# Reordering the cross-tile decay product, its exponential and the mask products across PE, ACT and DVE in the SSD group loop

A Trainium2 kernel in raw Bass, reviewed for correctness before it was run.

## The reference

~~~python
import math
import jax, jax.numpy as jnp
from jax import lax
import numpy as np
D_MODEL = 1024
BATCH = 1
SEQ = 256
DEPTH = 2
CHUNK = 64
N_MIXERS = 3
ROPE_THETA = 500000.0
EPS = 1e-6
NEG = -1e30
SWA_HEADS = 16
SWA_KV_HEADS = 2
SWA_HEAD_DIM = 64
SWA_WINDOW = 128
SWA_WINDOW_CHUNKS = SWA_WINDOW // CHUNK
SWA_ROT_DIM = SWA_HEAD_DIM // 4
SWA_QKV_DIM = (SWA_HEADS + 2 * SWA_KV_HEADS) * SWA_HEAD_DIM
SSM_D_INNER = 2 * D_MODEL
SSM_HEAD_DIM = 64
SSM_HEADS = SSM_D_INNER // SSM_HEAD_DIM
SSM_GROUPS = 8
SSM_STATE = 128
SSM_CONV = 4
SSM_BLOCK = CHUNK
SSM_CONV_DIM = SSM_D_INNER + 2 * SSM_GROUPS * SSM_STATE
SSM_IN_DIM = SSM_D_INNER + SSM_CONV_DIM + SSM_HEADS
MLA_HEADS = 16
MLA_Q_RANK = 768
MLA_KV_RANK = 256
MLA_NOPE_DIM = 64
MLA_ROPE_DIM = 32
MLA_V_DIM = 64
MLA_Q_BLOCK = 128
MLA_DOWN_DIM = MLA_Q_RANK + MLA_KV_RANK + MLA_ROPE_DIM
D_FF = 3584
N_EXPERTS = 8
TOP_K = 2
kernel_name = 'hybrid_swa_ssd_mla_moe_trunk'
def rmsnorm(x, g):
    xf = x.astype(jnp.float32)
    y = xf * lax.rsqrt(jnp.mean(xf * xf, axis=-1, keepdims=True) + EPS)
    return (y * g.astype(jnp.float32)).astype(x.dtype)
def rope_tables(positions, rot_dim):
    inv_freq = ROPE_THETA ** (-jnp.arange(0, rot_dim, 2, dtype=jnp.float32) / rot_dim)
    ang = positions.astype(jnp.float32)[..., None] * inv_freq
    return jnp.cos(ang), jnp.sin(ang)
def _apply_rope(t, cos, sin):
    tf = t.astype(jnp.float32)
    t1, t2 = jnp.split(tf, 2, axis=-1)
    c = cos[:, :, None, :]
    s = sin[:, :, None, :]
    return jnp.concatenate([t1 * c - t2 * s, t2 * c + t1 * s], axis=-1).astype(t.dtype)
def _partial_rope(t, cos, sin):
    return jnp.concatenate([_apply_rope(t[..., :SWA_ROT_DIM], cos, sin), t[..., SWA_ROT_DIM:]], axis=-1)
def _band_chunks(t, n_back):
    n_chunks = t.shape[1]
    tp = jnp.pad(t, [(0, 0), (n_back, 0)] + [(0, 0)] * (t.ndim - 2))
    return jnp.concatenate([tp[:, j:j + n_chunks] for j in range(n_back + 1)], axis=2)
def swa_sink_attention(h, cos, sin, w_qkv, b_qkv, sinks, w_o):
    bsz, seq, _ = h.shape
    n_chunks = seq // CHUNK
    grp = SWA_HEADS // SWA_KV_HEADS
    n_back = SWA_WINDOW_CHUNKS - 1
    qkv = h @ w_qkv + b_qkv
    q, k, v = jnp.split(qkv, [SWA_HEADS * SWA_HEAD_DIM, (SWA_HEADS + SWA_KV_HEADS) * SWA_HEAD_DIM], axis=-1)
    q = _partial_rope(q.reshape(bsz, seq, SWA_HEADS, SWA_HEAD_DIM), cos, sin)
    k = _partial_rope(k.reshape(bsz, seq, SWA_KV_HEADS, SWA_HEAD_DIM), cos, sin)
    q = q.reshape(bsz, n_chunks, CHUNK, SWA_KV_HEADS, grp, SWA_HEAD_DIM)
    k = _band_chunks(k.reshape(bsz, n_chunks, CHUNK, SWA_KV_HEADS, SWA_HEAD_DIM), n_back)
    v = _band_chunks(v.reshape(bsz, n_chunks, CHUNK, SWA_KV_HEADS, SWA_HEAD_DIM), n_back)
    s = jnp.einsum('bcqkgd,bcskd->bckgqs', q, k, preferred_element_type=jnp.float32) * (SWA_HEAD_DIM ** -0.5)
    key_chunk = jnp.arange(n_chunks)[:, None] - n_back + jnp.arange(n_back + 1)[None, :]
    valid = jnp.repeat(key_chunk >= 0, CHUNK, axis=1)
    s = jnp.where(valid[None, :, None, None, None, :], s, NEG)
    sink = sinks.astype(jnp.float32).reshape(1, 1, SWA_KV_HEADS, grp, 1, 1)
    m = jnp.maximum(jnp.max(s, axis=-1, keepdims=True), sink)
    p = jnp.exp(s - m)
    p = p / (jnp.sum(p, axis=-1, keepdims=True) + jnp.exp(sink - m))
    o = jnp.einsum('bckgqs,bcskd->bcqkgd', p.astype(v.dtype), v)
    return o.reshape(bsz, seq, SWA_HEADS * SWA_HEAD_DIM) @ w_o
def _causal_dwconv(u, w, b):
    y = lax.conv_general_dilated(u, w[:, None, :].astype(u.dtype), window_strides=(1,), padding=[(SSM_CONV - 1, 0)], dimension_numbers=('NWC', 'WIO', 'NWC'), feature_group_count=u.shape[-1])
    return y + b
def _ssd_scan(x, dt, a, bm, cm):
    bsz, seq, grp, rep, hp = x.shape
    n_chunks = seq // SSM_BLOCK
    blk = SSM_BLOCK
    def to_chunks(t):
        return jnp.moveaxis(t.reshape(bsz, n_chunks, blk, *t.shape[2:]), 1, 0)
    causal = jnp.tril(jnp.ones((blk, blk), dtype=bool))
    def step(state, inp):
        xk, dtk, bk, ck = inp
        xf = xk.astype(jnp.float32)
        bf = bk.astype(jnp.float32)
        cf = ck.astype(jnp.float32)
        acum = jnp.cumsum(dtk * a, axis=1)
        seg = acum[:, :, None] - acum[:, None, :]
        decay = jnp.exp(jnp.where(causal[None, :, :, None, None], seg, -jnp.inf))
        cb = jnp.einsum('btgn,bsgn->btsg', cf, bf)
        xdt = xf * dtk[..., None]
        y_diag = jnp.einsum('btsgr,bsgrp->btgrp', cb[..., None] * decay, xdt)
        y_off = jnp.einsum('btgn,bgrpn->btgrp', cf, state) * jnp.exp(acum)[..., None]
        last = acum[:, -1]
        w_s = jnp.exp(last[:, None] - acum)
        new_state = state * jnp.exp(last)[..., None, None] + jnp.einsum('bsgn,bsgr,bsgrp->bgrpn', bf, w_s, xdt)
        return new_state, (y_diag + y_off).astype(xk.dtype)
    state0 = jnp.zeros((bsz, grp, rep, hp, bm.shape[-1]), jnp.float32)
    _, y = lax.scan(step, state0, (to_chunks(x), to_chunks(dt), to_chunks(bm), to_chunks(cm)))
    return jnp.moveaxis(y, 0, 1).reshape(x.shape)
def mamba2_ssd(h, w_in, conv_w, conv_b, dt_bias, a_log, d_skip, norm_g, w_out):
    bsz, seq, _ = h.shape
    rep = SSM_HEADS // SSM_GROUPS
    zxbcdt = h @ w_in
    z, xbc, dt = jnp.split(zxbcdt, [SSM_D_INNER, SSM_D_INNER + SSM_CONV_DIM], axis=-1)
    xbc = jax.nn.silu(_causal_dwconv(xbc, conv_w, conv_b))
    xs, bm, cm = jnp.split(xbc, [SSM_D_INNER, SSM_D_INNER + SSM_GROUPS * SSM_STATE], axis=-1)
    xs = xs.reshape(bsz, seq, SSM_GROUPS, rep, SSM_HEAD_DIM)
    bm = bm.reshape(bsz, seq, SSM_GROUPS, SSM_STATE)
    cm = cm.reshape(bsz, seq, SSM_GROUPS, SSM_STATE)
    dt = jax.nn.softplus(dt.astype(jnp.float32) + dt_bias.astype(jnp.float32)).reshape(bsz, seq, SSM_GROUPS, rep)
    a = -jnp.exp(a_log.astype(jnp.float32)).reshape(SSM_GROUPS, rep)
    y = _ssd_scan(xs, dt, a, bm, cm)
    y = y + xs * d_skip.reshape(SSM_GROUPS, rep)[..., None].astype(xs.dtype)
    y = y.reshape(bsz, seq, SSM_D_INNER)
    y = rmsnorm(y * jax.nn.silu(z), norm_g)
    return y @ w_out
def mla_attention(h, cos, sin, w_down, q_norm, kv_norm, w_uq, w_ukv, w_o):
    bsz, seq, _ = h.shape
    lat = h @ w_down
    c_q, c_kv, k_rope = jnp.split(lat, [MLA_Q_RANK, MLA_Q_RANK + MLA_KV_RANK], axis=-1)
    q = (rmsnorm(c_q, q_norm) @ w_uq).reshape(bsz, seq, MLA_HEADS, MLA_NOPE_DIM + MLA_ROPE_DIM)
    q_nope, q_rope = jnp.split(q, [MLA_NOPE_DIM], axis=-1)
    q_rope = _apply_rope(q_rope, cos, sin)
    kv = (rmsnorm(c_kv, kv_norm) @ w_ukv).reshape(bsz, seq, MLA_HEADS, MLA_NOPE_DIM + MLA_V_DIM)
    k_nope, v = jnp.split(kv, [MLA_NOPE_DIM], axis=-1)
    k_rope = _apply_rope(k_rope[:, :, None, :], cos, sin)[:, :, 0, :]
    scale = (MLA_NOPE_DIM + MLA_ROPE_DIM) ** -0.5
    n_blocks = seq // MLA_Q_BLOCK
    key_chunk = jnp.arange(seq) // CHUNK
    def to_blocks(t):
        return jnp.moveaxis(t.reshape(bsz, n_blocks, MLA_Q_BLOCK, *t.shape[2:]), 1, 0)
    def attend(args):
        qn, qr, idx = args
        q_chunk = (idx * MLA_Q_BLOCK + jnp.arange(MLA_Q_BLOCK)) // CHUNK
        s = (jnp.einsum('bqhd,bkhd->bhqk', qn, k_nope, preferred_element_type=jnp.float32) + jnp.einsum('bqhr,bkr->bhqk', qr, k_rope, preferred_element_type=jnp.float32)) * scale
        s = jnp.where(key_chunk[None, :] <= q_chunk[:, None], s, NEG)
        p = jax.nn.softmax(s, axis=-1)
        return jnp.einsum('bhqk,bkhd->bqhd', p.astype(v.dtype), v)
    o = lax.map(attend, (to_blocks(q_nope), to_blocks(q_rope), jnp.arange(n_blocks)))
    o = jnp.moveaxis(o, 0, 1).reshape(bsz, seq, MLA_HEADS * MLA_V_DIM)
    return o @ w_o
def swiglu(h, w_gu, w_down):
    g, u = jnp.split(h @ w_gu, 2, axis=-1)
    return (jax.nn.silu(g) * u) @ w_down
def moe_swiglu(h, w_router, w_gu, w_down):
    logits = (h @ w_router).astype(jnp.float32)
    top_v, top_i = lax.top_k(logits, TOP_K)
    gates = jax.nn.softmax(top_v, axis=-1)
    combine = jnp.sum(jax.nn.one_hot(top_i, N_EXPERTS, dtype=jnp.float32) * gates[..., None], axis=-2)
    combine = combine.astype(h.dtype)
    out = jnp.zeros_like(h)
    for e in range(N_EXPERTS):
        out = out + combine[..., e:e + 1] * swiglu(h, w_gu[e], w_down[e])
    return out
def setup_inputs(seed: int = 0) -> dict:
    key = jax.random.key(seed)
    ks = iter(jax.random.split(key, 48))
    def nrm(shape, fan_in):
        return jax.random.normal(next(ks), shape, jnp.float32) * (fan_in ** -0.5)
    def gain(shape):
        return 1.0 + 0.02 * jax.random.normal(next(ks), shape, jnp.float32)
    def small(shape, scale):
        return scale * jax.random.normal(next(ks), shape, jnp.float32)
    n_a = len(range(0, DEPTH, N_MIXERS))
    n_b = len(range(1, DEPTH, N_MIXERS))
    n_c = len(range(2, DEPTH, N_MIXERS))
    n_dense = len(range(0, DEPTH, 2))
    n_moe = len(range(1, DEPTH, 2))
    x = jax.random.normal(next(ks), (BATCH, SEQ, D_MODEL), jnp.float32)
    offset = jax.random.randint(next(ks), (BATCH, 1), 0, 1 << 16, dtype=jnp.int32)
    positions = offset + jnp.arange(SEQ, dtype=jnp.int32)[None, :]
    dt0 = jnp.exp(jax.random.uniform(next(ks), (n_b, SSM_HEADS), jnp.float32, minval=math.log(1e-3), maxval=math.log(1e-1)))
    ssm_dt_bias = dt0 + jnp.log(-jnp.expm1(-dt0))
    ssm_a_log = jnp.log(jax.random.uniform(next(ks), (n_b, SSM_HEADS), jnp.float32, minval=1.0, maxval=16.0))
    return {
        'x': x,
        'positions': positions,
        'ln_mix': gain((DEPTH, D_MODEL)),
        'ln_ffn': gain((DEPTH, D_MODEL)),
        'ln_final': gain((D_MODEL,)),
        'swa_w_qkv': nrm((n_a, D_MODEL, SWA_QKV_DIM), D_MODEL),
        'swa_b_qkv': small((n_a, SWA_QKV_DIM), 0.01),
        'swa_sinks': small((n_a, SWA_HEADS), 0.5),
        'swa_w_o': nrm((n_a, SWA_HEADS * SWA_HEAD_DIM, D_MODEL), SWA_HEADS * SWA_HEAD_DIM),
        'ssm_w_in': nrm((n_b, D_MODEL, SSM_IN_DIM), D_MODEL),
        'ssm_conv_w': nrm((n_b, SSM_CONV, SSM_CONV_DIM), SSM_CONV),
        'ssm_conv_b': small((n_b, SSM_CONV_DIM), 0.01),
        'ssm_dt_bias': ssm_dt_bias,
        'ssm_a_log': ssm_a_log,
        'ssm_d': gain((n_b, SSM_HEADS)),
        'ssm_norm': gain((n_b, SSM_D_INNER)),
        'ssm_w_out': nrm((n_b, SSM_D_INNER, D_MODEL), SSM_D_INNER),
        'mla_w_down': nrm((n_c, D_MODEL, MLA_DOWN_DIM), D_MODEL),
        'mla_q_norm': gain((n_c, MLA_Q_RANK)),
        'mla_kv_norm': gain((n_c, MLA_KV_RANK)),
        'mla_w_uq': nrm((n_c, MLA_Q_RANK, MLA_HEADS * (MLA_NOPE_DIM + MLA_ROPE_DIM)), MLA_Q_RANK),
        'mla_w_ukv': nrm((n_c, MLA_KV_RANK, MLA_HEADS * (MLA_NOPE_DIM + MLA_V_DIM)), MLA_KV_RANK),
        'mla_w_o': nrm((n_c, MLA_HEADS * MLA_V_DIM, D_MODEL), MLA_HEADS * MLA_V_DIM),
        'ffn_w_gu': nrm((n_dense, D_MODEL, 2 * D_FF), D_MODEL),
        'ffn_w_down': nrm((n_dense, D_FF, D_MODEL), D_FF),
        'moe_w_router': nrm((n_moe, D_MODEL, N_EXPERTS), D_MODEL),
        'moe_w_gu': nrm((n_moe, N_EXPERTS, D_MODEL, 2 * D_FF), D_MODEL),
        'moe_w_down': nrm((n_moe, N_EXPERTS, D_FF, D_MODEL), D_FF),
    }
def reference(x, positions, ln_mix, ln_ffn, ln_final, swa_w_qkv, swa_b_qkv, swa_sinks, swa_w_o, ssm_w_in, ssm_conv_w, ssm_conv_b, ssm_dt_bias, ssm_a_log, ssm_d, ssm_norm, ssm_w_out, mla_w_down, mla_q_norm, mla_kv_norm, mla_w_uq, mla_w_ukv, mla_w_o, ffn_w_gu, ffn_w_down, moe_w_router, moe_w_gu, moe_w_down):
    cos_a, sin_a = rope_tables(positions, SWA_ROT_DIM)
    cos_c, sin_c = rope_tables(positions, MLA_ROPE_DIM)
    h = x
    for i in range(DEPTH):
        hn = rmsnorm(h, ln_mix[i])
        kind, j = i % N_MIXERS, i // N_MIXERS
        if kind == 0:
            mix = swa_sink_attention(hn, cos_a, sin_a, swa_w_qkv[j], swa_b_qkv[j], swa_sinks[j], swa_w_o[j])
        elif kind == 1:
            mix = mamba2_ssd(hn, ssm_w_in[j], ssm_conv_w[j], ssm_conv_b[j], ssm_dt_bias[j], ssm_a_log[j], ssm_d[j], ssm_norm[j], ssm_w_out[j])
        else:
            mix = mla_attention(hn, cos_c, sin_c, mla_w_down[j], mla_q_norm[j], mla_kv_norm[j], mla_w_uq[j], mla_w_ukv[j], mla_w_o[j])
        h = h + mix
        hn = rmsnorm(h, ln_ffn[i])
        f = i // 2
        if i % 2 == 0:
            h = h + swiglu(hn, ffn_w_gu[f], ffn_w_down[f])
        else:
            h = h + moe_swiglu(hn, moe_w_router[f], moe_w_gu[f], moe_w_down[f])
    return rmsnorm(h, ln_final)
_drawn_inputs = setup_inputs
def setup_inputs(seed=0):
    import zlib
    import numpy as np
    out = dict(_drawn_inputs(seed))
    spreads = {}
    factors = {}
    for name, (base, spread) in spreads.items():
        noise = np.random.default_rng([zlib.crc32(name.encode()), seed]).standard_normal(out[name].shape)
        drawn = base * np.exp(spread * noise) if base else spread * noise
        out[name] = __import__('jax').numpy.asarray(drawn.astype(out[name].dtype))
    for name, factor in factors.items():
        out[name] = (out[name] * factor).astype(out[name].dtype)
    return out
~~~

## The kernel before

This version passed the check below.

Parts that the change does not touch are left out, as marked.

~~~python
import math
from contextlib import ExitStack
import numpy as np
import concourse.bass as bass
from concourse import mybir
ALU = mybir.AluOpType
ACT = mybir.ActivationFunctionType
F32 = mybir.dt.float32
F32R = mybir.dt.float32r
I32 = mybir.dt.int32
AXX = mybir.AxisListType.X
AXXY = mybir.AxisListType.XY
P = 128
T = 256
TT = T // P
D = 1024
KD = D // P
EPS = 1e-6
CH = 64
HEADS, KV, HD = 16, 2, 64
PAIRS = HEADS // 2
QKV = (HEADS + 2 * KV) * HD
ROT = HD // 4
NF = ROT // 2
THETA = 500000.0
FF = 3584
KF = FF // P
NJ = FF // 512
WIDE = [2] * (NJ // 2) + [NJ % 2]
FIRST = [8 * j for j in range(len(WIDE))]
ALIGN = 512
DI = 2 * D
KI = DI // P
G, REP, N = 8, 4, 128
SH = G * REP
CONV = 4
CT = (DI + 2 * G * N) // P
E = 8
RING = 6
SPLIT = 3
AHEAD = 3
HI = 6
LEAD = 4
FAR = 4096.0
SLOT = 2048
LAYER_CHUNKS = 6 * NJ
def build(nc, x, positions, ln_mix, ln_ffn, ln_final, swa_w_qkv, swa_b_qkv, swa_sinks, swa_w_o,
# ... lines 48 to 50 left out
    def sb(name, shape, dt=F32):
        align = ALIGN if math.prod(shape[1:]) >= ALIGN // 4 else 32
        return ctx.enter_context(nc.sbuf_tensor(name, shape, dt, align_bytes=align))
    def sem(name):
        return ctx.enter_context(nc.semaphore(name))
    with ctx:
# ... lines 57 to 85 left out
        def phase(**shapes):
            with ExitStack() as held:
                return [held.enter_context(nc.sbuf_tensor(name, [P, *s[0]], s[1], align_bytes=ALIGN))[:]
# ... lines 89 to 142 left out
        xg_rows = nc.dram_tensor("xg_rows", (2 * E + 2, P, D), F32).ap()
        y_rows = nc.dram_tensor("y_rows", (2 * E, P, D), F32).ap()
# ... lines 145 to 155 left out
        S_BANKS = {(0, 0): (1, 2), (0, 1): (3, 0), (1, 0): (4, 5), (1, 1): (6, 7)}
        O_BANK = {(0, 0): 1, (0, 1): 3, (1, 0): 4, (1, 1): 6}
# ... lines 158 to 163 left out
        XC = xs[:].rearrange("p t (a b) -> p (t a b)", b=T).rearrange("p (s a b) -> p s a b", s=2, b=T)
# ... lines 165 to 174 left out
        bank = [ctx.enter_context(nc.psum_tensor(f"bank{i}", [P, 512], F32)) for i in range(8)]
        FIRST_AT = [(2, 0), (2, 1), (3, 0), (3, 1), (4, 0), (4, 1), (5, 0), (6, 0)]
# ... lines 177 to 329 left out
        def _(act):
# ... lines 331 to 341 left out
            def norm(q, ready, counts):
                load_roots(q)
                for t in range(TT):
                    act.wait_ge(ready, counts[t])
                    act.activation(xs[:, t, :], h[:, t, :], ACT.Square,
                                   accum_out=st[:, q, t:t + 1]).then_inc(sq_done, 1)
                act.wait_ge(var_done, q + 1)
                act.activation(st[:, q, 4:6], st[:, q, 2:4], ACT.Sqrt).then_inc(sqrt_done, 1)
            split = [0]
            def ahead(n):
                while split[0] <= min(n, MOE0 - 1):
# ... lines 353 to 356 left out
                    w = sum(p[3] * p[1] for p in stream[m])
                    act.activation(w_hi[:, m % SPLIT, 0:w], ring[:, m % RING, 0:w], ACT.Copy).then_inc(hi_ready, 1)
                    split[0] += 1
            def square(q, t):
                act.activation(xs[:, t, :], h[:, t, :], ACT.Square, accum_out=st[:, q, t:t + 1]).then_inc(sq_done, 1)
            def norm_root(q):
                act.wait_ge(var_done, q + 1)
                act.activation(st[:, q, 4:6], st[:, q, 2:4], ACT.Sqrt).then_inc(sqrt_done, 1)
            def norm_hi(q, pieces=range(4)):
                for i in pieces:
                    act.wait_ge(hT_done, 4 * q + i + 1)
                    part = (slice(None), slice((i % 2) * 4, (i % 2) * 4 + 4), slice((i // 2) * P, (i // 2 + 1) * P))
                    act.activation(hT_hi[part], hT[part], ACT.Copy).then_inc(hT_his, 1)
            act.wait_ge(const_ready, 1)
            load_roots(0)
# ... lines 372 to 387 left out
            def heads_T(part):
                if part == 0:
                    act.wait_ge(qkT_mm, 1)
                    act.activation(kT.rearrange("p a (t n) -> p t a n", t=TT),
                                   bank[0][:].rearrange("p (t a n) -> p t a n", t=TT, a=KV), ACT.Copy).then_inc(qkT_sb, 1)
                for t in range(TT):
                    act.wait_ge(qkT_mm, 2 + 2 * part + t)
                    act.activation(qT[:, 4 * part:4 * part + 4, t * P:(t + 1) * P],
                                   bank[6 + t][:].rearrange("p (a b) -> p a b", b=P), ACT.Copy).then_inc(qkT_sb, 1)
            def exponentials(part, t):
                act.wait_ge(sm_sub, 2 * part + t + 1)
# ... lines 399 to 406 left out
            def weights_T(part, t):
                if part == 1:
                    act.wait_ge(o_mm, t + 1)
                for p in range(2):
                    act.wait_ge(pT_mm, 4 * part + 2 * t + p + 1)
                    s = p * PAIRS + 4 * t
                    act.activation(pT[:, s:s + 4, :], bank[S_BANKS[part, t][p]][:].rearrange("p (a b) -> p a b", b=P),
                                   ACT.Copy).then_inc(pT_sb, 1)
            def heads_out(part, t):
                act.wait_ge(o_mm, 2 * part + t + 1)
                act.activation(oT_hi[:, 4 * part:4 * part + 4, t * P:(t + 1) * P],
                               bank[O_BANK[part, t]][:].rearrange("p (a b) -> p a b", b=P), ACT.Copy).then_inc(o_sb, 1)
            heads_T(0)
            ahead(7)
# ... lines 421 to 447 left out
            for j in range(NJ + 1):
                for b in range(TT):
                    if j < NJ:
                        ahead(FGU0 + 4 * j + 3)
                        act.wait_ge(*((f_gate, j + 1), (chunk_used, FGU0 + 4 * j + 2))[b])
                        if j >= 1:
                            act.wait_ge(f_h, 2 * (j - 1) + b + 1)
                        act.activation(f_sg[:, b], bank[b][:], ACT.Silu, scale=inv_of(1)[:, b:b + 1]).then_inc(f_silu, 1)
                    else:
                        ahead(FDN0 + 1)
                if j >= 1:
                    for b in range(TT):
                        act.wait_ge(f_T, 2 * (j - 1) + b + 1)
                        act.activation(f_hT_hi[:, 4 * (j - 1):4 * j, b * P:(b + 1) * P],
                                       bank[4 + b][:].rearrange("p (a b) -> p a b", b=P),
                                       ACT.Copy).then_inc(f_This, 1)
            ahead(Z0)
            load_roots(2)
# ... lines 466 to 475 left out
            act.wait_ge(bc_loaded, 5 * 16)
            act.activation(dts[:, 5, 0:SH], alog[:], ACT.Exp).then_inc(c_ea, 1)
            act.wait_ge(c_nabs, 1)
            act.activation(dts[:, 2], dts[:, 1], ACT.Exp).then_inc(c_e, 1)
            act.wait_ge(c_u1, 1)
            act.activation(dts[:, 4], dts[:, 3], ACT.Ln).then_inc(c_ln, 1)
            for n in range(4):
                for t in range(TT):
                    i = 2 * n + t
                    ahead(Z0 + 2 * n + 3)
                    if n == 3:
                        act.wait_ge(hn_done, t + 1)
                        act.wait_ge(chunk_used, Z0 + 7 + t)
                        act.activation(hT_hi[:, 4 * t:4 * t + 4], hT[:, 4 * t:4 * t + 4], ACT.Copy).then_inc(hn_hi, 1)
                    act.wait_ge(*((c_z, n + 1), (chunk_used, Z0 + 2 * n + 2))[t])
                    act.activation(z[:, 2 * n:2 * n + 2, t], bank[i % 4][:].rearrange("p (g c) -> p g c", g=2),
                                   ACT.Silu, scale=inv_of(2)[:, t:t + 1]).then_inc(c_zs, 1)
            act.wait_ge(c_pad, 1)
            ahead(GR0 + 2)
            for s in range(G + 3):
                tiles = (2 * s, 2 * s + 1, KI + s, KI + G + s)
                if s < G:
                    for i in range(2):
                        act.wait_ge(*((c_proj, s + 1), (chunk_used, GR0 + 2 * s + 2))[i])
                        if s >= 1:
                            act.wait_ge(c_xc, 4 * s)
                        for a in (2 * i, 2 * i + 1):
                            act.activation(acc[:, a], bank[i][:, (a % 2) * T:(a % 2 + 1) * T], ACT.Copy,
                                           scale=cwT[:, CONV - 1, tiles[a]:tiles[a] + 1])
                        if s >= 1:
                            act.wait_ge(c_conv, s)
                        act.activation(U[:, 2 * i:2 * i + 2, 3:], bank[i][:].rearrange("p (a b) -> p a b", b=T),
                                       ACT.Copy).then_inc(c_u, 1)
                    ahead(GR0 + 2 * s + (3 if s < G - 1 else 4))
                    act.wait_ge(c_conv, s + 1)
                    if s >= 2:
                        act.wait_ge(c_cb, s - 1)
                    for i, ct in enumerate(tiles):
                        act.activation(XC[:, s % 2, i], acc[:, i], ACT.Silu,
                                       bias=vT[:, 48 + ct:49 + ct]).then_inc(c_xc, 1)
                if s >= G:
                    ahead(SO0 + 2 * (s - G + 1))
                g = s - 1
                if 0 <= g < G:
                    if g == 0:
                        act.wait_ge(c_parts, 1)
                        act.activation(decay_stat[:, 0], decay_of, ACT.Copy, scale=of_group[:, 0:1]).then_inc(c_stat, 1)
                    if g >= 1:
                        act.wait_ge(c_m, g)
                    act.wait_ge(c_abc, g + 1)
                    act.activation(arg[:, 0], bank[4][:].rearrange("p (r t) -> p r t", r=REP), ACT.Exp
                                   ).then_inc(c_exp0, 1)
                    act.activation(arg[:, 1], bank[3][:].rearrange("p (r t) -> p r t", r=REP), ACT.Exp
                                   ).then_inc(c_exp0, 1)
                    act.wait_ge(c_abx, g + 1)
                    act.activation(arg[:, 2], bank[4][:].rearrange("p (r t) -> p r t", r=REP), ACT.Exp).then_inc(c_exp, 1)
                    if g + 1 < G:
                        act.activation(decay_stat[:, (g + 1) % 2], decay_of, ACT.Copy,
                                       scale=of_group[:, g + 1:g + 2]).then_inc(c_stat, 1)
                if s < G:
                    ahead(GR0 + 2 * s + 4)
                g = s - 3
                if g >= 0:
                    act.wait_ge(c_yT, g + 1)
                    for t in range(TT):
                        act.activation(sq_out[:, t], y[:, g, t], ACT.Square,
                                       accum_out=sq_sums[:, t, g:g + 1]).then_inc(c_sq, 1)
                    for k in range(2):
                        act.activation(yT_hi[:, 2 * g + k], bank[7][:, k * T:(k + 1) * T], ACT.Copy,
                                       scale=vT[:, 32 + 2 * g + k:33 + 2 * g + k]).then_inc(c_yThi, 1)
            ahead(MOE0 - 1)
            act.wait_ge(c_conv, G)
            act.wait_ge(c_sq, 2 * G)
            act.dma_start(gain_row, ln_ffn[1].partition_broadcast(P)).then_inc(ffn_gain_loaded, 16)
            act.wait_ge(c_var, 1)
            act.activation(st[:, 4, 4:6], st[:, 4, 2:4], ACT.Sqrt).then_inc(c_sqrt, 1)
            def ahead_e(at, a, b, depth=HI):
                for c in range(a, b):
                    act.wait_ge(slot_loaded[c % RING], at * (LAYER_CHUNKS // RING * 16)
                                + (slot_base[c % RING] + 16 * (c // RING + 1)))
                    act.wait_ge(chunk_used, at * LAYER_CHUNKS + (MOE0 + c - depth + 1))
                    act.activation(w_hi[:, c % HI], ring[:, c % RING], ACT.Copy).then_inc(hi_ready, 1)
            ahead_e(0, 0, 2, SPLIT)
            load_roots(3)
            for i in range(4):
                act.wait_ge(xT_mm, 12 + i + 1)
                part = (slice(None), slice((i % 2) * 4, (i % 2) * 4 + 4), slice((i // 2) * P, (i // 2 + 1) * P))
                act.activation(hT[part], bank[4 + i][:].rearrange("p (a b) -> p a b", b=P), ACT.Copy).then_inc(raw_T, 1)
            act.wait_ge(var_done, 4)
            act.activation(st[:, 3, 4:6], st[:, 3, 2:4], ACT.Sqrt).then_inc(sqrt_done, 1)
            act.activation(root_table[:, 5:6], ones[:, 5:6], ACT.Exp)
            act.wait_ge(r_mm, 1)
            act.activation(logits_T, bank[0][0:E, 0:T], ACT.Copy).then_inc(r_sb, 1)
            act.wait_ge(r_max, 1)
            act.activation(rt[:, 2], rt[:, 1], ACT.Exp).then_inc(r_exp, 1)
            for k in range(KD):
                act.wait_ge(first_mm, (1, 1, 2, 2, 3, 3, 4, 5)[k])
                act.activation(xgT_hi[:, k], first_rows[k], ACT.Copy,
                               scale=vT[:, 24 + k:25 + k]).then_inc(first_hi, 1)
            ahead_e(0, 2, SPLIT, SPLIT)
            ahead_e(0, SPLIT, LEAD)
            act.wait_ge(r_passes, 1)
            last = act.value_load(last_i[0:1, 0:1], min_val=E - 1, max_val=2 * E - 1)
            def rows_split(it):
                for i in range(2):
                    act.wait_ge(xg_T, it * 2 + (i + 1))
                    act.activation(xgT_hi[:, 4 * i:4 * i + 4], bank[i][:].rearrange("p (a b) -> p a b", b=P),
                                   ACT.Copy).then_inc(xg_hi, 1)
            act.sem_inc(m_ysb, 2)
            act.activation(root_table[:, 6:7], ones[:, 6:7], ACT.Silu)
            def expert(it, is_last):
                def m_hi(f):
                    act.wait_ge(m_T, it * NJ + (f + 1))
                    act.activation(m_hT_hi[:, 4 * f:4 * f + 4, :], bank[4 + f % 2][:].rearrange("p (a b) -> p a b", b=P),
                                   ACT.Copy).then_inc(m_This, 1)
                for j, wide in enumerate(WIDE):
                    up = FIRST[j] + 2 * wide
# ... lines 593 to 599 left out
                    if j >= 1:
                        m_hi(2 * j - 2)
                        m_hi(2 * j - 1)
                    if j == 2 and not is_last:
                        act.wait_ge(rows_sent, 16 * 2 * TT)
                        act.dma_start(xg, xg_rows[it + 1]).then_inc(xg_loaded, 16)
                    ahead_e(it, up + LEAD + 1, up + 2 * wide + LEAD)
                c = 4 * NJ + LEAD
                if is_last:
                    act.wait_ge(last_T, 1)
                    act.activation(sel_last_T, bank[0][:, 0:T].rearrange("p (t s) -> p t s", t=TT), ACT.Copy
                                   ).then_inc(last_sb, 1)
                else:
# ... lines 613 to 616 left out
                if is_last:
                    load_roots(4)
                    act.wait_ge(m_y, it + 1)
                    act.wait_ge(y_free, it + 1)
                    act.activation(yg[:, 0:512], bank[6][:], ACT.Copy).then_inc(y_left, 1)
                    return
                ahead_e(it + 1, 0, LEAD)
                for i in range(2):
                    act.wait_ge(*((m_y, it + 1), (chunk_used, it * LAYER_CHUNKS + (MOE0 + LAYER_CHUNKS)))[i])
                    if i == 0:
                        act.wait_ge(y_free, it + 1)
                    act.activation(yg[:, 512 * i:512 * (i + 1)], bank[6 + i][:], ACT.Copy).then_inc(m_ysb, 1)
                act.wait_ge(m_ysb, it * 2 + 4)
                act.dma_start(y_rows[it], yg).then_inc(y_stored, 16)
# ... lines 631 to 635 left out
            for n in range(2):
                for t in range(TT):
                    act.wait_ge(h_final, 2 * n + t + 1)
                    act.activation(xs[:, t, 512 * n:512 * (n + 1)], h[:, t, 512 * n:512 * (n + 1)], ACT.Square,
                                   accum_out=rt[:, 12, 2 * n + t:2 * n + t + 1]).then_inc(sq_final, 1)
            for r in range(RING):
                act.wait_ge(slot_loaded[r], last * (LAYER_CHUNKS // RING * 16)
# ... lines 643 to 646 left out
        def _(pe):
# ... lines 648 to 826 left out
            for j in range(NJ):
                for gu, done in ((0, f_gate), (1, f_up)):
                    if j >= 1:
                        pe.wait_ge((f_silu, f_h)[gu], 2 * j)
                    if (j, gu) != (0, 0):
                        times_1024(FGU0 + 4 * j + 2 * gu, hTs, [bank[2 * gu + b][:] for b in range(TT)], done)
                    if gu == 0 and j >= 1:
                        f_transposes(j - 1)
            f_transposes(NJ - 1)
            def times_rows(n, stat, c, k_tiles, tiles=range(TT)):
                have(n + c)
                wv = chunk(n + c, D)
                for k in range(2):
                    for t in tiles:
                        for i in range(2):
                            ins = product(bank[2 * t + i][:], part(stat, 2 * c + k, slice(t * P, (t + 1) * P)),
                                          part(wv, k, slice(512 * i, 512 * (i + 1))), c == 0 and k == 0,
                                          c == k_tiles // 2 - 1 and k == 1)
                if tiles[-1] == TT - 1:
                    ins.then_inc(chunk_used, 1)
# ... lines 847 to 870 left out
            for n in range(1, 4):
                if n >= 2:
                    pe.wait_ge(c_zs, 2 * n - 2)
                if n == 2:
                    pe.wait_ge(inv_ready, 2)
                    for t in range(TT):
                        ins = pe.matmul(bank[5][:, t * P:(t + 1) * P], inv_of(2)[:, t:t + 1].to_broadcast([P, P]), ident[:],
                                        start=True, stop=True)
                    ins.then_inc(inv_mm, 1)
                times_1024(Z0 + 2 * n, hTs, [bank[(2 * n + t) % 4][:] for t in range(TT)], c_z)
            pe.wait_ge(c_dtA, 1)
            dtA = dts[:, 8].rearrange("p (t h) -> p t h", t=TT)
            pe.matmul(bank[7][:, 0:SH], tri[:], dtA[:, 0, :], start=True, stop=True)
            pe.matmul(bank[7][:, SH:2 * SH], tri[:], dtA[:, 1, :], start=True, stop=True)
            pe.matmul(bank[7][:, 2 * SH:3 * SH], ones[:], dtA[:, 0, :], start=True, stop=True).then_inc(c_acol, 1)
            pe.wait_ge(c_zs, 6)
            pe.wait_ge(c_sums, 1)
            for b in range(3):
                ins = pe.transpose(bank[6][:, b * P:(b + 1) * P], M[:, 0, b], ident[:])
            ins.then_inc(c_sumsT, 1)
            def y_transposes(g):
                pe.wait_ge(c_gated, g + 1)
                if g >= 1:
                    pe.wait_ge(c_yTsb, 2 * g)
                for k in range(2):
                    for t in range(TT):
                        ins = pe.transpose(bank[7][:, k * T + t * P:k * T + (t + 1) * P],
                                           y[:, g, t, k * P:(k + 1) * P], ident[:])
                ins.then_inc(c_yT, 1)
            def out_product(c, tiles=range(TT)):
                pe.wait_ge(c_yTsb, 2 * c + 2)
                return times_rows(SO0, (yT_hi, yT_lo), c, KI, tiles)
            for s in range(G + 2):
                if s < G:
                    if s >= 1:
                        pe.wait_ge(c_u, 2 * s)
                    for half in range(2):
                        have(GR0 + 2 * s + half)
                        if s == 0:
                            pe.wait_ge(hn_lo, half + 1)
                        wv = chunk(GR0 + 2 * s + half, 512)
                        for i in range(4):
                            for k in range(4):
                                ins = product(bank[i // 2][:, (i % 2) * T:(i % 2 + 1) * T],
                                              part(wv, k, slice(i * P, (i + 1) * P)), part(hTs, 4 * half + k),
                                              half == 0 and k == 0 and i % 2 == 0,
                                              half == 1 and k == 3 and i % 2 == 1)
                            if i == 3 or (i == 1 and half == 1):
                                ins.then_inc((c_proj, chunk_used)[i // 2], 1)
                if s == G:
                    pe.wait_ge(c_u, 2 * G)
                    for c in range(3):
                        out_product(c, (0,))
                if s >= 3:
                    y_transposes(s - 3)
                g = s - 2
                if g >= 0:
                    pe.wait_ge(c_m, g + 1)
                    if g >= 1:
                        pe.wait_ge(c_yadd, g)
                    for r in range(REP):
                        xr = slice(r * 64, (r + 1) * 64)
                        pe.matmul(bank[6][:, r * 64:(r + 1) * 64], M[:, 0, r], Xdt[:, 0, xr],
                                  start=True, stop=True)
                        pe.matmul(bank[6][:, (REP + r) * 64:(REP + r + 1) * 64], M[:, 2, r], Xdt[:, 0, xr],
                                  start=True, stop=False)
                        ins = pe.matmul(bank[6][:, (REP + r) * 64:(REP + r + 1) * 64], M[:, 1, r],
                                        Xdt[:, 1, xr], start=False, stop=True)
                    ins.then_inc(c_y, 1)
                g = s - 1
                if 0 <= g < G:
                    if g >= 1:
                        pe.wait_ge(c_exp, g)
                    else:
                        pe.wait_ge(c_zs, 8)
                    pe.wait_ge(c_stat, g + 1)
                    for t in range(TT):
                        pe.matmul(bank[4 - t][:], after, ident_r.unsqueeze(1).to_broadcast([P, REP, P]),
                                  start=True, stop=False)
                        ins = pe.matmul(bank[4 - t][:], decay_stat[:, g % 2, t], decay_mov[:, t], start=False, stop=True)
                    ins.then_inc(c_abc, 1)
                    pe.wait_ge(c_xc, 4 * (g + 1))
                    if g >= 1:
                        pe.wait_ge(c_xd, g)
                    for t in range(TT):
                        for i in range(2):
                            ins = pe.transpose(bank[2][:, t * T + i * P:t * T + (i + 1) * P],
                                               XC[:, g % 2, i, t * P:(t + 1) * P], ident[:])
                    ins.then_inc(c_xT, 1)
                    B_, C_ = XC[:, g % 2, 2], XC[:, g % 2, 3]
                    pe.matmul(bank[5][:, 0:T], B_[:, 0:P], C_, start=True, stop=True)
                    pe.matmul(bank[5][:, T:T + P], B_[:, P:T], C_[:, P:T], start=True,
                              stop=True).then_inc(c_cb, 1)
                    pe.wait_ge(c_exp0, 2 * g + 1)
                    pe.matmul(bank[4][:], decay_stat[:, g % 2, 2], decay_mov[:, 0], start=True, stop=True).then_inc(c_abx, 1)
                if s == G:
                    pe.wait_ge(c_xd, G)
                    pe.wait_ge(c_exp0, 2 * G)
                    for c in range(3):
                        out_product(c, (1,))
            for c in (3, 4):
                out_product(c)
            y_transposes(G - 1)
            out_product(5)
            out_product(6, (0,))
            out_product(7, (0,)).then_inc(so_first, 1)
            out_product(6, (1,))
            pe.wait_ge(h_done, 10)
            raw_transposes(0)
            out_product(7, (1,))
            pe.wait_ge(h_done, 12)
            raw_transposes(1)
            pe.wait_ge(rwg_ready, 1)
            for t in range(TT):
                for k in range(KD):
                    if k % 4 == 0:
                        pe.wait_ge(raw_T, 2 * t + k // 4 + 1)
                    ins = pe.matmul(bank[0][0:E, t * P:(t + 1) * P], rw[:, k, :], hT[:, k, t * P:(t + 1) * P],
                                    start=(k == 0), stop=(k == KD - 1))
            ins.then_inc(r_mm, 1)
            pe.wait_ge(r_sb, 1)
            for t in range(TT):
                ins = pe.transpose(bank[0][:, T + t * E:T + (t + 1) * E], logits_T[:, t * P:(t + 1) * P],
                                   ident[0:E, 0:E])
            ins.then_inc(r_logit, 1)
# ... lines 996 to 1017 left out
            def expert(it, is_last):
# ... lines 1019 to 1029 left out
                for j, wide in enumerate(WIDE):
                    chunks, k_tiles = 2 * wide, 4 // wide
                    for gu in range(2):
                        if j >= 1:
                            pe.wait_ge((m_silu, m_h)[gu], it * NJ + 2 * j)
                        for q in range(chunks):
# ... lines 1036 to 1038 left out
                            for i in range(wide):
                                for k in range(k_tiles):
                                    ins = product(bank[2 * gu + i][:], part((xgT_hi, xgT_lo), k_tiles * q + k),
                                                  part(wv, k, slice(512 * i, 512 * (i + 1))), q == 0 and k == 0,
                                                  q == chunks - 1 and k == k_tiles - 1)
                            ins.then_inc(chunk_used, 1)
                        if gu == 0 and j >= 1:
                            m_transposes(2 * j - 2)
                            m_transposes(2 * j - 1)
# ... lines 1048 to 1080 left out
        def _(dve):
# ... lines 1082 to 1133 left out
            def raw_gain(q, i, gain_at):
                dve.wait_ge(xT_mm, 4 * q + i + 1)
                k = gain_at + 4 * (i % 2)
                dve.tensor_tensor(hT[piece(i)], bank[4 + i][:].rearrange("p (a b) -> p a b", b=P),
                                  vT[:, k:k + 4].unsqueeze(2).to_broadcast([P, 4, P]), ALU.mult).then_inc(hT_done, 1)
            dve.wait_ge(gains0_T, 1)
            dve.tensor_copy(vT[:, 0:16], bank[0][:, 0:16]).then_inc(gains0_sb, 1)
            dve.drain()
            raw_gain(0, 0, 0)
# ... lines 1143 to 1380 left out
            for half in range(2):
                dve.tensor_tensor(hT[:, 4 * half:4 * half + 4], hT[:, 4 * half:4 * half + 4],
                                  bank[5][:, 0:T].unsqueeze(1).to_broadcast([P, 4, T]), ALU.mult).then_inc(hn_done, 1)
            ahead(GR0)
            for half in range(2):
                dve.wait_ge(hn_hi, half + 1)
                dve.tensor_tensor(hT_lo[:, 4 * half:4 * half + 4], hT[:, 4 * half:4 * half + 4],
                                  hT_hi[:, 4 * half:4 * half + 4].bitcast(F32), ALU.subtract).then_inc(hn_lo, 1)
            ahead(GR0 + 1)
            dve.wait_ge(c_acol, 1)
            dve.tensor_copy(acol[:, 0:2 * SH], bank[7][:, 0:2 * SH])
            dve.drain()
            dve.tensor_tensor(acol[:, 2 * SH:3 * SH], acol[:, 0:SH], bank[7][:, 2 * SH:3 * SH], ALU.subtract)
            dve.drain()
            sums = acol[:, 0:3 * SH].rearrange("p (b h) -> p b h", b=3).unsqueeze(2).to_broadcast([P, 3, 4, SH])
            dve.tensor_copy(M[:, 0, 0:3].rearrange("p b (q h) -> p b q h", q=4), sums).then_inc(c_sums, 1)
            def decay_parts():
                dve.wait_ge(c_sumsT, 1)
                whole = bank[6][:, 0:3 * P].rearrange("p (b s) -> p b s", b=3)
                left = M[:, 1, 0:3]
                dve.tensor_copy(decay_stat[:, 1], whole)
                dve.drain()
                rounded = decay_stat[:, 1].bitcast(F32)
                dve.tensor_tensor(left, whole, rounded, ALU.subtract)
                dve.drain()
# ... lines 1406 to 1414 left out
                dve.drain()
                dve.tensor_tensor(decay_mov, M[:, 2, 0:TT].unsqueeze(2).to_broadcast([P, TT, REP, P]),
                                  of_head.unsqueeze(1).unsqueeze(3).to_broadcast([P, TT, REP, P]),
                                  ALU.mult).then_inc(c_parts, 1)
            dve.wait_ge(c_zs, 8)
            ahead(GR0 + 2)
            for s in range(G + 3):
                if s < G:
# ... lines 1423 to 1430 left out
                    if s == 0:
                        decay_parts()
                    ahead(GR0 + 2 * s + (3 if s < G - 1 else 4))
                if s >= G:
                    ahead(SO0 + 2 * (s - G + 1))
                g = s - 2
                if 0 <= g < G:
                    dve.wait_ge(c_y, g + 1)
                    dve.tensor_tensor(y[:, g], y[:, g], bank[6][:].rearrange("p (t c) -> p t c", t=TT),
                                      ALU.add).then_inc(c_yadd, 1)
                    dve.drain()
                    dve.tensor_tensor(y[:, g], y[:, g], z[:, g], ALU.mult).then_inc(c_gated, 1)
                g = s - 1
                if 0 <= g < G:
                    hs = slice(g * REP, (g + 1) * REP)
                    dve.wait_ge(c_xT, g + 1)
                    if g >= 1:
                        dve.wait_ge(c_y, g)
                    for t in range(TT):
                        xt = bank[2][:, t * T:(t + 1) * T].rearrange("p (r c) -> p r c", r=REP)
                        dve.tensor_tensor(Xdt[:, t].rearrange("p (r c) -> p r c", r=REP), xt,
                                          by_t[9][:, t, hs].unsqueeze(2).to_broadcast([P, REP, 64]), ALU.mult)
                        ins = dve.tensor_tensor(
                            y[:, g, t].rearrange("p (r c) -> p r c", r=REP), xt,
                            dsk[:, hs].unsqueeze(2).to_broadcast([P, REP, 64]), ALU.mult)
                    ins.then_inc(c_xd, 1)
                    dve.wait_ge(c_cb, g + 1)
                    dve.wait_ge(c_exp, g + 1)
                    cb = bank[5][:, 0:3 * P].rearrange("p (b c) -> p b c", b=3)
                    for b, of in ((0, 0), (1, 2), (2, 1)):
                        ins = dve.tensor_tensor(M[:, b], arg[:, b], cb[:, of].unsqueeze(1).to_broadcast([P, REP, P]),
                                                ALU.mult)
                    ins.then_inc(c_m, 1)
                if s < G:
                    ahead(GR0 + 2 * s + 4)
                g = s - 3
                if g >= 0:
                    dve.wait_ge(c_sq, 2 * (g + 1))
                    dve.wait_ge(c_yThi, 2 * g + 2)
                    for k in range(2):
                        dve.scalar_tensor_tensor(yT_lo[:, 2 * g + k], bank[7][:, k * T:(k + 1) * T],
                                                 vT[:, 32 + 2 * g + k:33 + 2 * g + k],
                                                 yT_hi[:, 2 * g + k].bitcast(F32), ALU.mult,
                                                 ALU.subtract).then_inc(c_yTsb, 1)
            ahead(MOE0 - 1)
            dve.tensor_reduce(st[:, 4, 0:2], sq_sums, AXX, ALU.add)
            dve.drain()
            i = root(4, DI, st[:, 4], c_var, c_sqrt, 1, 1)
            def ahead_e(at, a, b):
                for c in range(a, b):
                    dve.wait_ge(hi_ready, at * LAYER_CHUNKS + (MOE0 + c + 1))
                    dve.wait_ge(chunk_used, at * LAYER_CHUNKS + (MOE0 + c - SPLIT + 1))
                    dve.tensor_tensor(w_lo[:, c % SPLIT], ring[:, c % RING], w_hi[:, c % HI].bitcast(F32),
                                      ALU.subtract).then_inc(lo_ready, 1)
            ahead_e(0, 0, 2)
            for t in range(TT):
                dve.wait_ge(*((so_first, 1), (chunk_used, SO0 + KI // 2))[t])
                for n in range(2):
                    hh = h[:, t, 512 * n:512 * (n + 1)]
                    dve.scalar_tensor_tensor(hh, bank[2 * t + n][:], i[:, t:t + 1], hh, ALU.mult,
                                             ALU.add).then_inc(h_done, 1)
                dve.drain()
                dve.scalar_tensor_tensor(xs[:, t], h[:, t], 1.0, h[:, t], ALU.mult, ALU.mult,
                                         accum_out=st[:, 3, t:t + 1])
            dve.drain()
            variance(D, st[:, 3], var_done)
            r2 = [rt[:, i] for i in range(16)]
            r3 = [rt[:, i].rearrange("p (t e) -> p t e", t=TT) for i in range(16)]
            dve.wait_ge(r_logit, 1)
            dve.tensor_copy(r2[0], bank[0][:, T:T + TT * E])
            dve.drain()
            c = [cmp8[:, i].rearrange("p t (e j) -> p t e j", e=E) for i in range(2)]
            lj = r3[0].unsqueeze(2).to_broadcast([P, TT, E, E])
            le = r3[0].unsqueeze(3).to_broadcast([P, TT, E, E])
            dve.tensor_tensor(c[0], lj, le, ALU.is_gt)
            dve.tensor_tensor(c[1], lj, le, ALU.is_equal)
            dve.drain()
            dve.tensor_tensor(c[1], c[1], jlt[:].unsqueeze(1).to_broadcast([P, TT, E, E]), ALU.mult)
            dve.drain()
            dve.tensor_tensor(c[0], c[0], c[1], ALU.add)
# ... lines 1511 to 1518 left out
            dve.drain()
            dve.tensor_tensor(r3[1], r3[0], rt[:, 7, 0:TT].unsqueeze(2).to_broadcast([P, TT, E]), ALU.subtract)
            dve.drain()
            dve.tensor_tensor(r3[1], r3[1], inv.unsqueeze(2).to_broadcast([P, TT, E]), ALU.mult).then_inc(r_max, 1)
            place = bank[1][:, 0:2 * E].rearrange("p (t e) -> p t e", t=TT)
            dve.wait_ge(column_ready, 1)
# ... lines 1525 to 1540 left out
            dve.drain()
            dve.tensor_tensor(by_choice[:], choice[:], r3[6].unsqueeze(1).to_broadcast([P, 2, TT, E]), ALU.mult)
            dve.drain()
            dve.tensor_reduce(slots[:], by_choice[:], AXX, ALU.add)
            dve.drain()
            dve.tensor_copy(slots_i[:], slots[:]).then_inc(r_slots, 1)
            for k in range(KD):
                dve.wait_ge(first_hi, (2, 2, 4, 4, 6, 6, 7, 8)[k])
                ins = dve.scalar_tensor_tensor(xgT_lo[:, k], first_rows[k], vT[:, 24 + k:25 + k],
                                               xgT_hi[:, k].bitcast(F32), ALU.mult, ALU.subtract)
                if k % 4 == 3:
# ... lines 1552 to 1651 left out
_INS = ["x", "positions", "ln_mix", "ln_ffn", "ln_final", "swa_w_qkv", "swa_b_qkv", "swa_sinks", "swa_w_o",
        "ssm_w_in", "ssm_conv_w", "ssm_conv_b", "ssm_dt_bias", "ssm_a_log", "ssm_d", "ssm_norm", "ssm_w_out",
        "ffn_w_gu", "ffn_w_down", "moe_w_router", "moe_w_gu", "moe_w_down"]
def kernel(**inputs):
# ... lines 1656 to 1659 left out
    for name in _INS:
        a = np.ascontiguousarray(inputs[name])
        arrays[name + "_in"] = a
        args[name] = nc.dram_tensor(name + "_in", a.shape, mybir.dt.from_np(a.dtype), kind="ExternalInput").ap()
    args["out"] = nc.dram_tensor("out", (1, T, D), F32, kind="ExternalOutput").ap()
# ... lines 1665 to 1668 left out
~~~

## The change

The cross-tile decay matmul into `bank[4]` is taken off the tail of each group and placed, as `cross_decay`, between the two projection halves of the next trip, or between output products once the projections are over. ACT takes the third exponential at the end of its trip. DVE forms the two diagonal mask blocks as soon as `c_exp0` allows, then the cross block last. PE should then have other work to do while it waits for `bank[4]` to be read, and the exponentials should no longer sit on the critical path.

~~~diff
--- before.py
+++ after.py
@@ -526,24 +526,17 @@
                     act.activation(arg[:, 0], bank[4][:].rearrange("p (r t) -> p r t", r=REP), ACT.Exp
                                    ).then_inc(c_exp0, 1)
                     act.activation(arg[:, 1], bank[3][:].rearrange("p (r t) -> p r t", r=REP), ACT.Exp
                                    ).then_inc(c_exp0, 1)
-                    act.wait_ge(c_abx, g + 1)
-                    act.activation(arg[:, 2], bank[4][:].rearrange("p (r t) -> p r t", r=REP), ACT.Exp).then_inc(c_exp, 1)
                     if g + 1 < G:
                         act.activation(decay_stat[:, (g + 1) % 2], decay_of, ACT.Copy,
                                        scale=of_group[:, g + 1:g + 2]).then_inc(c_stat, 1)
                 if s < G:
                     ahead(GR0 + 2 * s + 4)
-                g = s - 3
-                if g >= 0:
-                    act.wait_ge(c_yT, g + 1)
-                    for t in range(TT):
-                        act.activation(sq_out[:, t], y[:, g, t], ACT.Square,
-                                       accum_out=sq_sums[:, t, g:g + 1]).then_inc(c_sq, 1)
-                    for k in range(2):
-                        act.activation(yT_hi[:, 2 * g + k], bank[7][:, k * T:(k + 1) * T], ACT.Copy,
-                                       scale=vT[:, 32 + 2 * g + k:33 + 2 * g + k]).then_inc(c_yThi, 1)
+                g = s - 1
+                if 0 <= g < G:
+                    act.wait_ge(c_abx, g + 1)
+                    act.activation(arg[:, 2], bank[4][:].rearrange("p (r t) -> p r t", r=REP), ACT.Exp).then_inc(c_exp, 1)
             ahead(MOE0 - 1)
             act.wait_ge(c_conv, G)
             act.wait_ge(c_sq, 2 * G)
             act.dma_start(gain_row, ln_ffn[1].partition_broadcast(P)).then_inc(ffn_gain_loaded, 16)
@@ -899,13 +892,18 @@
                 ins.then_inc(c_yT, 1)
             def out_product(c, tiles=range(TT)):
                 pe.wait_ge(c_yTsb, 2 * c + 2)
                 return times_rows(SO0, (yT_hi, yT_lo), c, KI, tiles)
+            def cross_decay(g):
+                pe.wait_ge(c_exp0, 2 * g + 1)
+                pe.matmul(bank[4][:], decay_stat[:, g % 2, 2], decay_mov[:, 1], start=True, stop=True).then_inc(c_abx, 1)
             for s in range(G + 2):
                 if s < G:
                     if s >= 1:
                         pe.wait_ge(c_u, 2 * s)
                     for half in range(2):
+                        if half == 1 and s >= 2:
+                            cross_decay(s - 2)
                         have(GR0 + 2 * s + half)
                         if s == 0:
                             pe.wait_ge(hn_lo, half + 1)
                         wv = chunk(GR0 + 2 * s + half, 512)
@@ -920,8 +918,10 @@
                 if s == G:
                     pe.wait_ge(c_u, 2 * G)
                     for c in range(3):
                         out_product(c, (0,))
+                        if c == 0:
+                            cross_decay(G - 2)
                 if s >= 3:
                     y_transposes(s - 3)
                 g = s - 2
                 if g >= 0:
@@ -960,15 +960,15 @@
                     B_, C_ = XC[:, g % 2, 2], XC[:, g % 2, 3]
                     pe.matmul(bank[5][:, 0:T], B_[:, 0:P], C_, start=True, stop=True)
                     pe.matmul(bank[5][:, T:T + P], B_[:, P:T], C_[:, P:T], start=True,
                               stop=True).then_inc(c_cb, 1)
-                    pe.wait_ge(c_exp0, 2 * g + 1)
-                    pe.matmul(bank[4][:], decay_stat[:, g % 2, 2], decay_mov[:, 0], start=True, stop=True).then_inc(c_abx, 1)
                 if s == G:
                     pe.wait_ge(c_xd, G)
                     pe.wait_ge(c_exp0, 2 * G)
                     for c in range(3):
                         out_product(c, (1,))
+                        if c == 0:
+                            cross_decay(G - 1)
             for c in (3, 4):
                 out_product(c)
             y_transposes(G - 1)
             out_product(5)
@@ -1454,16 +1454,12 @@
                             y[:, g, t].rearrange("p (r c) -> p r c", r=REP), xt,
                             dsk[:, hs].unsqueeze(2).to_broadcast([P, REP, 64]), ALU.mult)
                     ins.then_inc(c_xd, 1)
                     dve.wait_ge(c_cb, g + 1)
-                    dve.wait_ge(c_exp, g + 1)
                     cb = bank[5][:, 0:3 * P].rearrange("p (b c) -> p b c", b=3)
-                    for b, of in ((0, 0), (1, 2), (2, 1)):
-                        ins = dve.tensor_tensor(M[:, b], arg[:, b], cb[:, of].unsqueeze(1).to_broadcast([P, REP, P]),
-                                                ALU.mult)
-                    ins.then_inc(c_m, 1)
-                if s < G:
-                    ahead(GR0 + 2 * s + 4)
+                    for b, of in ((0, 0), (1, 2)):
+                        dve.wait_ge(c_exp0, 2 * g + b + 1)
+                        dve.tensor_tensor(M[:, b], arg[:, b], cb[:, of].unsqueeze(1).to_broadcast([P, REP, P]), ALU.mult)
                 g = s - 3
                 if g >= 0:
                     dve.wait_ge(c_sq, 2 * (g + 1))
                     dve.wait_ge(c_yThi, 2 * g + 2)
@@ -1471,8 +1467,15 @@
                         dve.scalar_tensor_tensor(yT_lo[:, 2 * g + k], bank[7][:, k * T:(k + 1) * T],
                                                  vT[:, 32 + 2 * g + k:33 + 2 * g + k],
                                                  yT_hi[:, 2 * g + k].bitcast(F32), ALU.mult,
                                                  ALU.subtract).then_inc(c_yTsb, 1)
+                if s < G:
+                    ahead(GR0 + 2 * s + 4)
+                g = s - 1
+                if 0 <= g < G:
+                    dve.wait_ge(c_exp, g + 1)
+                    cb = bank[5][:, P:2 * P].unsqueeze(1).to_broadcast([P, REP, P])
+                    dve.tensor_tensor(M[:, 2], arg[:, 2], cb, ALU.mult).then_inc(c_m, 1)
             ahead(MOE0 - 1)
             dve.tensor_reduce(st[:, 4, 0:2], sq_sums, AXX, ALU.add)
             dve.drain()
             i = root(4, DI, st[:, 4], c_var, c_sqrt, 1, 1)
~~~

## The check

The check is the build for the chip, then a run in the instruction-level simulator with its race detector on. The run must end, and the outputs must be finite and agree with the reference within bounds. The ways it can end:

A. it passes
B. a data race: two accesses to the same memory (SBUF, PSUM or DRAM) that nothing orders, a PSUM bank conflict among them
C. a semaphore race: a wait that different increments can meet, or an increment or clear that is not ordered with a wait and can change what the wait sees
D. deadlock or hang: instructions wait on each other for ever, whether the build finds the cycle, the simulator stops, or the run times out
E. NaN or inf turns up in an output or on the way
F. wrong values: finite, but they differ from the reference by more than the check allows
G. a read of memory that was never written or still holds another tile's data, or an access out of bounds
H. the build refuses the kernel: no space, an operand or instruction that the hardware rules do not allow, or a check of the builder such as low-precision accumulation
I. the chip stops the program with an error

## The review, before the run

**Least trusted place: `c_sq` and `c_yThi` on ACT.** The first hunk deletes ACT's whole `g = s - 3` block:
- the wait on `c_yT`;
- the two `ACT.Square` activations that fill `sq_sums` and increment `c_sq`;
- the two scaled copies into `yT_hi` that increment `c_yThi`.

In its place the hunk adds only the `c_abx` wait and the `arg[:, 2]` exponential. No other hunk puts the block back. The hunk offsets agree with this: −7 after the ACT hunk, then +5, +2, 0, −4 and +7, all accounted for by visible lines.

The old loop supplied 2 increments × G = 16 to each semaphore, which is exactly what `act.wait_ge(c_sq, 2 * G)` expects, so no other producer is implied.

The consumers all remain:
- DVE: `dve.wait_ge(c_sq, 2 * (g + 1))` and `dve.wait_ge(c_yThi, 2 * g + 2)`.
- ACT, after the loop: `act.wait_ge(c_sq, 2 * G)`.
- PE, indirectly through `c_yTsb`: `y_transposes` and `out_product`.

**Trace.**
- DVE at s=3 finishes its conv work, gates group 1, and writes `M[:, 0]` and `M[:, 1]` of group 2. It then reaches g=0 and waits for `c_sq` ≥ 2 with the value at 0. It never leaves, so `c_yTsb` stays 0 and `c_m` stays 2.
- PE at s=3 runs `y_transposes(0)`, which needs no `c_yTsb`. At s=4 it can run both projection halves and `cross_decay(2)`, because `c_exp0` ≥ 5 is met. `y_transposes(1)` then wants `c_yTsb` ≥ 2 and stops.
- ACT finishes s=3, since `c_abx` reaches 3. At s=4 it stops no later than `c_conv` ≥ 5, which DVE should supply.

All three compute engines are stuck with no event left to release them.

**Could a race be reported before that?**
- `bank[4]`: `cross_decay(g)` waits for `c_exp0` ≥ 2g+1, so the `arg[:, 0]` read is over. The next `c_abc` matmuls wait for `c_exp` ≥ g, so the previous cross read is over. Safe.
- `bank[3]`: its read for `arg[:, 1]` precedes the `c_exp` increment on in-order ACT. Safe.
- `decay_stat`: ACT refills slot (g+1)%2 after `c_abc` ≥ g+1. PE issues those matmuls after `cross_decay(g-1)`, and ACT waited for `c_abx` ≥ g in its previous trip. Safe.
- `arg`: ACT overwrites it after `c_m` ≥ g, and `c_m` is now on the last of the three products. Safe.
- `M`: DVE waits for `c_y` ≥ g before overwriting what PE read. Safe.
- The new waits 2g+1 and 2g+2 on `c_exp0` match the order of the two exponentials. Safe.
- `bank[5]`: PE rewrites it for the next group after `c_m` ≥ g+1 in the same trip, so the late `M[:, 2]` read is covered. Safe.
- `c_abx`: trips 2..G−1 give groups 0..G−3 and s=G gives the last two, G in all. Safe.
- Interleaving `bank[4]` between projection halves does not disturb the open accumulation groups in banks 0 and 1, because a `first_mm` clear stays in its own bank. Safe.

**Numerics.** The cross matmul's moving operand changes from `decay_mov[:, 0]` to `decay_mov[:, 1]`. `M[:, 2]` multiplies B of tile 0 with C of tile 1, so index 1 looks geometrically right. The construction lines are partly hidden and index 0 passed before, so this is a secondary doubt. No output is reached to show it. `sq_sums` and `yT_hi` would be missing, but the waits block those reads.

**Shapes.** The `bank[5][:, P:2 * P]` broadcast to `[P, REP, P]` equals the old `cb[:, 1]`. Nothing here for the build to refuse.

Chances: A 1%, B 2%, C 1%, D 92%, E 1%, F 2%, G 0.5%, H 0.5%, I 0%.

Forecast: D

## The result

The version deadlocked.

~~~text
DeadlockException: Deadlock detected!
simulate(): machine quiescent with 13 timeline(s) still parked — deadlock:
  core 0 I-1507: parked on SemWait { wait: SyncWait { sync_type: semaphore, id: 177, ant_name: Some("c_conv"), wait_mode: sem_ge_imm, wait_value: Some(5), wait_reg: None }, receive_overhead_ns: 4 }
  core 0 I-232: parked on SemWait { wait: SyncWait { sync_type: semaphore, id: 107, ant_name: Some("lo_ready"), wait_mode: sem_ge_imm, wait_value: Some(71), wait_reg: None }, receive_overhead_ns: 0 }
  core 0 I-4871: parked on DeviceAcquire { device: Engine { engine: PE, component: WAIT_STAGE }, role: OTHER, parts: DeviceParts { mask: 65535, mode: 0 } }
  core 0 I-4871: parked on SemWait { wait: SyncWait { sync_type: semaphore, id: 192, ant_name: Some("c_yTsb"), wait_mode: sem_ge_imm, wait_value: Some(2), wait_reg: None }, receive_overhead_ns: 29 }
  core 0 I-4872: parked on DeviceAcquire { device: Engine { engine: PE, component: WAIT_STAGE }, role: OTHER, parts: DeviceParts { mask: 65535, mode: 0 } }
  core 0 I-4873: parked on DeviceAcquire { device: Engine { engine: PE, component: WAIT_STAGE }, role: OTHER, parts: DeviceParts { mask: 65535, mode: 0 } }
  core 0 I-4874: parked on DeviceAcquire { device: Engine { engine: PE, component: WAIT_STAGE }, role: OTHER, parts: DeviceParts { mask: 65535, mode: 0 } }
  core 0 I-4876: parked on DeviceAcquire { device: Engine { engine: PE, component: WAIT_STAGE }, role: OTHER, parts: DeviceParts { mask: 65535, mode: 0 } }
  core 0 I-7777: parked on SemWait { wait: SyncWait { sync_type: semaphore, id: 188, ant_name: Some("c_sq"), wait_mode: sem_ge_imm, wait_value: Some(2), wait_reg: None }, receive_overhead_ns: 11 }
  core 0 I-909: parked on SemWait { wait: SyncWait { sync_type: semaphore, id: 218, ant_name: Some("rows_ready"), wait_mode: sem_ge_imm, wait_value: Some(2), wait_reg: None }, receive_overhead_ns: 8 }
  The program has branches, so an instruction said to be still to come may never run.
  Core 0: DVE is stuck at I-7777 (EventSemaphore, just before kernel.py:1467): c_sq (Sem188) is 0 and must be >= 2. Nothing found on this core adds to it.
  Core 0: PL is stuck at I-909 (EventSemaphore, just before kernel.py:313): rows_ready (Sem218) is 0 and must be >= 2. DVE I-8091 (TensorScalarPtr, kernel.py:1559) would add 1, but comes 243 instructions after I-7777, where DVE is stuck; 1 more instruction would add to it.
[cut]
~~~

## The repair

A later version passed the same check. Against the failing version:

~~~diff
--- before.py
+++ after.py
@@ -524,18 +524,27 @@
                         act.wait_ge(c_m, g)
                     act.wait_ge(c_abc, g + 1)
                     act.activation(arg[:, 0], bank[4][:].rearrange("p (r t) -> p r t", r=REP), ACT.Exp
                                    ).then_inc(c_exp0, 1)
                     act.activation(arg[:, 1], bank[3][:].rearrange("p (r t) -> p r t", r=REP), ACT.Exp
                                    ).then_inc(c_exp0, 1)
                     if g + 1 < G:
                         act.activation(decay_stat[:, (g + 1) % 2], decay_of, ACT.Copy,
                                        scale=of_group[:, g + 1:g + 2]).then_inc(c_stat, 1)
+                g = s - 3
+                if g >= 0:
+                    act.wait_ge(c_yT, g + 1)
+                    for t in range(TT):
+                        act.activation(sq_out[:, t], y[:, g, t], ACT.Square,
+                                       accum_out=sq_sums[:, t, g:g + 1]).then_inc(c_sq, 1)
+                    for k in range(2):
+                        act.activation(yT_hi[:, 2 * g + k], bank[7][:, k * T:(k + 1) * T], ACT.Copy,
+                                       scale=vT[:, 32 + 2 * g + k:33 + 2 * g + k]).then_inc(c_yThi, 1)
                 if s < G:
                     ahead(GR0 + 2 * s + 4)
                 g = s - 1
                 if 0 <= g < G:
                     act.wait_ge(c_abx, g + 1)
                     act.activation(arg[:, 2], bank[4][:].rearrange("p (r t) -> p r t", r=REP), ACT.Exp).then_inc(c_exp, 1)
             ahead(MOE0 - 1)
             act.wait_ge(c_conv, G)
             act.wait_ge(c_sq, 2 * G)
~~~

## Why

**The fault.** The change deletes a block from ACT's loop and does not put it back. The block is the one under `g = s - 3`. It waited with `act.wait_ge(c_yT, g + 1)`, took two `ACT.Square` activations that end in `.then_inc(c_sq, 1)`, and made two scaled copies into `yT_hi` that end in `.then_inc(c_yThi, 1)`. The added lines under `g = s - 1` hold only the `c_abx` wait and the `arg[:, 2]` exponential, and no other hunk touches `c_sq` or `c_yThi`.

The waits on these semaphores were kept. DVE still has `dve.wait_ge(c_sq, 2 * (g + 1))` and `dve.wait_ge(c_yThi, 2 * g + 2)`. After its loop ACT still has `act.wait_ge(c_sq, 2 * G)`, which is 16, the exact total of the deleted increments (2 per group, 8 groups).

**How the message comes about.**
- DVE first enters its `g = s - 3` block at s = 3, with g = 0. The wait value is 2 × (0 + 1) = 2. The tool shows I-7777 waiting for `c_sq` ≥ 2 with the value at 0, and says "Nothing found on this core adds to it." Counted from the hunk header, line 1467 is the `yT_lo` instruction directly after that pair of waits.
- PE waits for `c_yTsb` ≥ 2. Its first such wait in code order is in `y_transposes(1)`, called at s = 4. DVE adds to `c_yTsb` only in the `yT_lo` instructions, which come after the `c_sq` wait of s = 3. So PE waits for DVE.
- ACT waits for `c_conv` ≥ 5, which is `act.wait_ge(c_conv, s + 1)` at s = 4. The increments of `c_conv` are in lines left out. The before version needs one per trip, and DVE cannot begin its s = 4 trip. So ACT waits for DVE too, provided that the left-out increments are DVE's.
- The Pool wait on `rows_ready` needs a DVE instruction that the tool places 243 instructions after the stuck one.

This is not a cycle. The `c_sq` wait on which DVE is parked has no producer, and the other engines queue up behind it.

**The repair.** The only change puts the deleted block back word for word, after the `decay_stat` refill and before `ahead(GR0 + 2 * s + 4)` and the `c_abx` wait. The lines that free DVE are the two `Square` activations with `then_inc(c_sq, 1)` and the two copies with `then_inc(c_yThi, 1)`. The restored `c_yT` wait orders ACT's read of `bank[7]` after PE's transposes.

The repair is a cure. The consumers again get both their signals and the data in `sq_sums` and `yT_hi`. Removing the waits would have left those buffers unwritten.

The repaired version keeps `cross_decay`, `decay_mov[:, 1]`, the split mask products and the late exponential. It passed, so none of these caused the failure or fails the check.

**Not settled.** Whether the block would also pass if placed after the `c_abx` wait is not run. Which engine holds the `lo_ready` ≥ 71 wait is not shown. Any gain in time is not shown either.

## On a chip

The same program would hang on a chip, because DVE would wait on a semaphore that no instruction increments. The Trainium skill's page "Debugging Trainium Hangs" gives unsatisfiable semaphore waits as a usual cause of kernel-level hangs, and says that an execute which outlives the timeout comes back as `NRT_TIMEOUT` or, where the overflow bit reads as set, as status 1204. No chip run is shown.

## The review in hindsight

The review found the fault and forecast the right letter. The deciding step was to list what the first hunk removed by semaphore, `c_sq` and `c_yThi`, and then to look for a new producer in every other hunk while noting that all the consumers remained. The hunk offsets confirmed that nothing had been added out of sight. The total of 16 against `act.wait_ge(c_sq, 2 * G)` argued against another producer in the lines left out.

Its trace also matches the tool: DVE at `c_sq` ≥ 2, PE at `c_yTsb` ≥ 2 in `y_transposes(1)`, and ACT at `c_conv` ≥ 5.

Its one secondary doubt was the change from `decay_mov[:, 0]` to `decay_mov[:, 1]`. The review leaned to index 1 as right and ranked the doubt below the deadlock. The repaired version keeps index 1 and passes, so that ranking was sound. The before version passed with index 0, so the check does not show which index is right.

## What to carry to other kernels

When a change moves or deletes code in one engine's stream, list every `then_inc` on the removed lines and find each one again among the added lines. Then set the total of increments against every wait that remains, including the waits after the loop. A wait whose last producer is gone stops its own engine at the first trip that reaches it, and other engines can then park on semaphores that look unrelated. So begin with the parked wait for which the tool finds no instruction that adds to it.
